# Final output stage: last token tile finished and stored in four column quarters over two DMA queues

A Trainium2 kernel in raw Bass, reviewed for correctness before it was run.

## The reference

~~~python
import math
import jax, jax.numpy as jnp
from jax import lax
import numpy as np
D_MODEL = 1024
BATCH = 1
SEQ = 256
DEPTH = 2
N_EVEN = (DEPTH + 1) // 2
N_ODD = DEPTH // 2
D_A = D_MODEL // 2
A_CONV = 3
D_B = D_MODEL // 2
POOL_WINDOWS = (2, 4, 8, 16)
POOL_GROUPS = len(POOL_WINDOWS)
POOL_GC = D_B // POOL_GROUPS
EV_IN = 3 * D_A + D_B
EV_MIX = D_A + D_B
D_C = D_MODEL // 2
HEAD_DIM = 64
H_C = D_C // HEAD_DIM
Q_BLOCK = 128
D_D = D_MODEL // 2
D_CONV = 31
OD_IN = 3 * D_C + H_C + 2 * D_D
OD_MIX = D_C + D_D
D_FF = int(math.ceil((8 * D_MODEL / 3) / 256) * 256)
ALPHA = (2.0 * DEPTH) ** 0.25
BETA = (8.0 * DEPTH) ** -0.25
LN_EPS = 1e-5
def layer_norm(x, g, b):
    x32 = x.astype(jnp.float32)
    mu = jnp.mean(x32, axis=-1, keepdims=True)
    var = jnp.mean(jnp.square(x32 - mu), axis=-1, keepdims=True)
    y = (x32 - mu) * lax.rsqrt(var + LN_EPS)
    return (y * g.astype(jnp.float32) + b.astype(jnp.float32)).astype(x.dtype)
def causal_dwconv(x, w):
    k = w.shape[0]
    return lax.conv_general_dilated(
        x, w[:, None, :].astype(x.dtype), window_strides=(1,), padding=[(k - 1, 0)],
        dimension_numbers=("NWC", "WIO", "NWC"), feature_group_count=x.shape[-1])
def short_gated_conv(p_a, conv_w):
    b_gate = p_a[..., :D_A]
    c_gate = p_a[..., D_A:2 * D_A]
    val = p_a[..., 2 * D_A:]
    return b_gate * causal_dwconv(c_gate * val, conv_w)
def multiscale_pool(u, w_grp, scale):
    bsz, s, _ = u.shape
    u32 = u.astype(jnp.float32).reshape(bsz, s, POOL_GROUPS, POOL_GC)
    cs = jnp.cumsum(u32, axis=1)
    pos = jnp.arange(s)
    pooled = []
    for g, win in enumerate(POOL_WINDOWS):
        c = cs[:, :, g]
        lagged = jnp.pad(c, ((0, 0), (win, 0), (0, 0)))[:, :s]
        cnt = jnp.minimum(pos + 1, win).astype(jnp.float32)[None, :, None]
        pooled.append((c - lagged) / cnt)
    pooled = (jnp.stack(pooled, axis=2) - u32).astype(u.dtype)
    y = jnp.einsum("bsgc,gcd->bsgd", pooled, w_grp).reshape(bsz, s, D_B)
    return y * scale
def forgetting_attention(q, k, v, log_f):
    s_len = q.shape[1]
    cum = jnp.cumsum(log_f.astype(jnp.float32), axis=1).transpose(0, 2, 1)
    scale = 1.0 / math.sqrt(HEAD_DIM)
    outs = []
    for blk in range(s_len // Q_BLOCK):
        q0, q1 = blk * Q_BLOCK, (blk + 1) * Q_BLOCK
        logits = jnp.einsum("bqhd,bkhd->bhqk", q[:, q0:q1], k[:, :q1]).astype(jnp.float32) * scale
        logits = logits + cum[:, :, q0:q1, None] - cum[:, :, None, :q1]
        mask = jnp.arange(q0, q1)[:, None] >= jnp.arange(q1)[None, :]
        logits = jnp.where(mask[None, None], logits, -1e30)
        probs = jax.nn.softmax(logits, axis=-1).astype(v.dtype)
        outs.append(jnp.einsum("bhqk,bkhd->bqhd", probs, v[:, :q1]))
    return jnp.concatenate(outs, axis=1)
def conformer_conv(p_d, dw_w, dw_b, cn_g, cn_b):
    h = p_d[..., :D_D] * jax.nn.sigmoid(p_d[..., D_D:])
    h = causal_dwconv(h, dw_w) + dw_b
    h = layer_norm(h, cn_g, cn_b)
    return jax.nn.silu(h)
def even_mixer(x, w_in, conv_w, pool_w, pool_scale, w_out):
    p = x @ w_in
    y_a = short_gated_conv(p[..., :3 * D_A], conv_w)
    y_b = multiscale_pool(p[..., 3 * D_A:], pool_w, pool_scale)
    return jnp.concatenate([y_a, y_b], axis=-1) @ w_out
def odd_mixer(x, w_in, forget_b, dw_w, dw_b, cn_g, cn_b, w_out):
    bsz, s, _ = x.shape
    p = x @ w_in
    q = p[..., :D_C].reshape(bsz, s, H_C, HEAD_DIM)
    k = p[..., D_C:2 * D_C].reshape(bsz, s, H_C, HEAD_DIM)
    v = p[..., 2 * D_C:3 * D_C].reshape(bsz, s, H_C, HEAD_DIM)
    log_f = jax.nn.log_sigmoid((p[..., 3 * D_C:3 * D_C + H_C] + forget_b).astype(jnp.float32))
    y_c = forgetting_attention(q, k, v, log_f).reshape(bsz, s, D_C)
    y_d = conformer_conv(p[..., 3 * D_C + H_C:], dw_w, dw_b, cn_g, cn_b)
    return jnp.concatenate([y_c, y_d], axis=-1) @ w_out
def swiglu(x, w_in, w_out):
    h = x @ w_in
    return (jax.nn.silu(h[..., :D_FF]) * h[..., D_FF:]) @ w_out
def first_inputs(seed: int = 0) -> dict:
    key = jax.random.key(seed)
    ks = jax.random.split(key, 24)
    f32 = jnp.float32
    nrm = lambda k, shape, s: jax.random.normal(k, shape, f32) * s
    x = jax.random.normal(ks[0], (BATCH, SEQ, D_MODEL), f32)
    ev_w_in = nrm(ks[1], (N_EVEN, D_MODEL, EV_IN), D_MODEL ** -0.5)
    ev_conv_w = nrm(ks[2], (N_EVEN, A_CONV, D_A), A_CONV ** -0.5)
    ev_pool_w = nrm(ks[3], (N_EVEN, POOL_GROUPS, POOL_GC, POOL_GC), POOL_GC ** -0.5)
    ev_pool_scale = 1.0 + nrm(ks[4], (N_EVEN, D_B), 0.1)
    ev_w_out = nrm(ks[5], (N_EVEN, EV_MIX, D_MODEL), EV_MIX ** -0.5 * BETA)
    col_scale = jnp.ones((OD_IN,), f32).at[2 * D_C:3 * D_C].set(BETA)
    od_w_in = nrm(ks[6], (N_ODD, D_MODEL, OD_IN), D_MODEL ** -0.5) * col_scale
    od_forget_b = jax.random.uniform(ks[7], (N_ODD, H_C), f32, 1.0, 4.0)
    od_dw_w = nrm(ks[8], (N_ODD, D_CONV, D_D), D_CONV ** -0.5)
    od_dw_b = nrm(ks[9], (N_ODD, D_D), 0.02)
    od_cn_g = 1.0 + nrm(ks[10], (N_ODD, D_D), 0.05)
    od_cn_b = nrm(ks[11], (N_ODD, D_D), 0.02)
    od_w_out = nrm(ks[12], (N_ODD, OD_MIX, D_MODEL), OD_MIX ** -0.5 * BETA)
    ln_mix_g = 1.0 + nrm(ks[13], (DEPTH, D_MODEL), 0.05)
    ln_mix_b = nrm(ks[14], (DEPTH, D_MODEL), 0.02)
    ln_ffn_g = 1.0 + nrm(ks[15], (DEPTH, D_MODEL), 0.05)
    ln_ffn_b = nrm(ks[16], (DEPTH, D_MODEL), 0.02)
    ffn_w_in = nrm(ks[17], (DEPTH, D_MODEL, 2 * D_FF), D_MODEL ** -0.5)
    ffn_w_out = nrm(ks[18], (DEPTH, D_FF, D_MODEL), D_FF ** -0.5 * BETA)
    return {"x": x, "ev_w_in": ev_w_in, "ev_conv_w": ev_conv_w, "ev_pool_w": ev_pool_w,
            "ev_pool_scale": ev_pool_scale, "ev_w_out": ev_w_out, "od_w_in": od_w_in,
            "od_forget_b": od_forget_b, "od_dw_w": od_dw_w, "od_dw_b": od_dw_b,
            "od_cn_g": od_cn_g, "od_cn_b": od_cn_b, "od_w_out": od_w_out,
            "ln_mix_g": ln_mix_g, "ln_mix_b": ln_mix_b, "ln_ffn_g": ln_ffn_g,
            "ln_ffn_b": ln_ffn_b, "ffn_w_in": ffn_w_in, "ffn_w_out": ffn_w_out}
def first_block(x, ev_w_in, ev_conv_w, ev_pool_w, ev_pool_scale, ev_w_out, od_w_in,
              od_forget_b, od_dw_w, od_dw_b, od_cn_g, od_cn_b, od_w_out,
              ln_mix_g, ln_mix_b, ln_ffn_g, ln_ffn_b, ffn_w_in, ffn_w_out):
    for layer in range(DEPTH):
        i = layer // 2
        if layer % 2 == 0:
            mix = even_mixer(x, ev_w_in[i], ev_conv_w[i], ev_pool_w[i], ev_pool_scale[i], ev_w_out[i])
        else:
            mix = odd_mixer(x, od_w_in[i], od_forget_b[i], od_dw_w[i], od_dw_b[i],
                            od_cn_g[i], od_cn_b[i], od_w_out[i])
        x = layer_norm(ALPHA * x + mix, ln_mix_g[layer], ln_mix_b[layer])
        x = layer_norm(ALPHA * x + swiglu(x, ffn_w_in[layer], ffn_w_out[layer]),
                       ln_ffn_g[layer], ln_ffn_b[layer])
    return x
ATTN_HEADS = 8
ATTN_WIDTH = ATTN_HEADS * HEAD_DIM
GLA_HEADS = 4
GLA_DK = 64
GLA_DV = 128
GLA_K_WIDTH = GLA_HEADS * GLA_DK
GLA_V_WIDTH = GLA_HEADS * GLA_DV
GLA_GATE_RANK = 16
GLA_TAU = 16.0
GLA_CHUNK = 64
MIX_WIDTH = ATTN_WIDTH + GLA_V_WIDTH
IN_WIDTH = 3 * ATTN_WIDTH + 2 * GLA_K_WIDTH + 2 * GLA_V_WIDTH + GLA_GATE_RANK
D_FF_2 = -(-8 * D_MODEL // (3 * 256)) * 256
ROPE_THETA = 500000.0
ROPE_DIM = HEAD_DIM // 4
DILATED_PATTERNS = ((128, 1), (512, 4), (2048, 16))
N_PATTERNS = len(DILATED_PATTERNS)
N_KEYS = DILATED_PATTERNS[0][0] // DILATED_PATTERNS[0][1] + 1
RMS_EPS = 1e-6
F32 = jnp.float32
def rmsnorm(x, g):
    xf = x.astype(F32)
    y = xf * lax.rsqrt(jnp.mean(xf * xf, axis=-1, keepdims=True) + RMS_EPS)
    return (y * g.astype(F32)).astype(x.dtype)
def rope_partial(x, pos):
    half = ROPE_DIM // 2
    inv = ROPE_THETA ** (-(jnp.arange(half, dtype=F32) * 2.0) / ROPE_DIM)
    ang = pos.astype(F32)[:, None] * inv[None, :]
    cos = jnp.cos(ang)[None, :, None, :]
    sin = jnp.sin(ang)[None, :, None, :]
    xr = x[..., :ROPE_DIM].astype(F32)
    x1, x2 = xr[..., :half], xr[..., half:]
    rot = jnp.concatenate([x1 * cos - x2 * sin, x2 * cos + x1 * sin], axis=-1).astype(x.dtype)
    return jnp.concatenate([rot, x[..., ROPE_DIM:]], axis=-1)
def dilated_attention(q, k, v):
    B, S, H, hd = q.shape
    nblk = S // Q_BLOCK
    dists = jnp.concatenate([d * jnp.arange(w // d + 1) for (w, d) in DILATED_PATTERNS])
    q_blocks = q.reshape(B, nblk, Q_BLOCK, H, hd).transpose(1, 0, 2, 3, 4)
    starts = jnp.arange(nblk) * Q_BLOCK
    scale = hd ** -0.5
    def block(args):
        q_blk, start = args
        pos = start + jnp.arange(Q_BLOCK)
        idx = pos[:, None] - dists[None, :]
        valid = idx >= 0
        idx_c = jnp.maximum(idx, 0)
        kg = jnp.take(k, idx_c, axis=1).astype(F32)
        vg = jnp.take(v, idx_c, axis=1).astype(F32)
        s = jnp.einsum('bqhd,bqnhd->bhqn', q_blk.astype(F32), kg) * scale
        s = jnp.where(valid[None, None], s, -jnp.inf)
        s = s.reshape(B, H, Q_BLOCK, N_PATTERNS, N_KEYS)
        lse = jax.nn.logsumexp(s, axis=-1, keepdims=True)
        p = jnp.exp(s - lse)
        o_pat = jnp.einsum('bhqpn,bqpnhd->bhqpd', p,
                           vg.reshape(B, Q_BLOCK, N_PATTERNS, N_KEYS, H, hd))
        w = jax.nn.softmax(lse, axis=-2)
        o = jnp.sum(w * o_pat, axis=-2)
        return o.transpose(0, 2, 1, 3).astype(q.dtype)
    out = lax.map(block, (q_blocks, starts))
    return out.transpose(1, 0, 2, 3, 4).reshape(B, S, H, hd)
def gla_chunked(q, k, v, g):
    B, S, H, dk = q.shape
    dv = v.shape[-1]
    C = GLA_CHUNK
    nc = S // C
    def chunks(t):
        return t.astype(F32).reshape(B, nc, C, H, t.shape[-1]).transpose(1, 0, 3, 2, 4)
    causal = jnp.tril(jnp.ones((C, C), dtype=bool))
    def step(state, inp):
        qc, kc, vc, gc = inp
        b = jnp.cumsum(gc, axis=-2)
        o_inter = jnp.einsum('bhtk,bhkv->bhtv', qc * jnp.exp(b), state)
        diff = b[:, :, :, None, :] - b[:, :, None, :, :]
        decay = jnp.exp(jnp.where(causal[None, None, :, :, None], diff, -jnp.inf))
        attn = jnp.einsum('bhtk,bhsk,bhtsk->bhts', qc, kc, decay)
        o_intra = jnp.einsum('bhts,bhsv->bhtv', attn, vc)
        b_last = b[:, :, -1:, :]
        state = jnp.exp(b_last[:, :, 0, :])[..., None] * state + \
            jnp.einsum('bhsk,bhsv->bhkv', kc * jnp.exp(b_last - b), vc)
        return state, o_intra + o_inter
    s0 = jnp.zeros((B, H, dk, dv), F32)
    _, o = lax.scan(step, s0, (chunks(q) * (dk ** -0.5), chunks(k), chunks(v), chunks(g)))
    return o.transpose(1, 0, 3, 2, 4).reshape(B, S, H, dv).astype(v.dtype)
def hybrid_mixer(h, w_in, gla_w_gate_up, gla_b_gate, gla_out_norm, attn_out_norm, w_out):
    B, S, _ = h.shape
    proj = h @ w_in
    cuts = [ATTN_WIDTH, 2 * ATTN_WIDTH, 3 * ATTN_WIDTH,
            3 * ATTN_WIDTH + GLA_K_WIDTH, 3 * ATTN_WIDTH + 2 * GLA_K_WIDTH,
            3 * ATTN_WIDTH + 2 * GLA_K_WIDTH + GLA_V_WIDTH,
            3 * ATTN_WIDTH + 2 * GLA_K_WIDTH + 2 * GLA_V_WIDTH]
    aq, ak, av, gq, gk, gv, gr, g_low = jnp.split(proj, cuts, axis=-1)
    pos = jnp.arange(S)
    aq = rope_partial(aq.reshape(B, S, ATTN_HEADS, HEAD_DIM), pos)
    ak = rope_partial(ak.reshape(B, S, ATTN_HEADS, HEAD_DIM), pos)
    av = av.reshape(B, S, ATTN_HEADS, HEAD_DIM)
    a_out = dilated_attention(aq, ak, av).reshape(B, S, ATTN_WIDTH)
    a_out = rmsnorm(a_out, attn_out_norm)
    z = g_low @ gla_w_gate_up + gla_b_gate
    log_alpha = jax.nn.log_sigmoid(z.astype(F32)) / GLA_TAU
    o = gla_chunked(gq.reshape(B, S, GLA_HEADS, GLA_DK),
                    gk.reshape(B, S, GLA_HEADS, GLA_DK),
                    gv.reshape(B, S, GLA_HEADS, GLA_DV),
                    log_alpha.reshape(B, S, GLA_HEADS, GLA_DK))
    o = rmsnorm(o, gla_out_norm.reshape(GLA_HEADS, GLA_DV)).reshape(B, S, GLA_V_WIDTH)
    g_out = o * jax.nn.silu(gr)
    mixed = jnp.concatenate([a_out, g_out], axis=-1)
    return mixed @ w_out
def swiglu_2(h, w_gate, w_up, w_down):
    return (jax.nn.silu(h @ w_gate) * (h @ w_up)) @ w_down
def second_inputs(seed: int = 0) -> dict:
    key = jax.random.key(seed)
    ks = jax.random.split(key, 16)
    L, D = DEPTH, D_MODEL
    def nrm(k, shape, fan_in):
        return jax.random.normal(k, shape, F32) * (fan_in ** -0.5)
    def gain(k, shape):
        return 1.0 + 0.05 * jax.random.normal(k, shape, F32)
    return {
        "x": jax.random.normal(ks[0], (BATCH, SEQ, D), F32),
        "mix_pre_norm": gain(ks[1], (L, D)),
        "mix_post_norm": gain(ks[2], (L, D)),
        "ffn_pre_norm": gain(ks[3], (L, D)),
        "ffn_post_norm": gain(ks[4], (L, D)),
        "w_in": nrm(ks[5], (L, D, IN_WIDTH), D),
        "gla_w_gate_up": nrm(ks[6], (L, GLA_GATE_RANK, GLA_K_WIDTH), GLA_GATE_RANK),
        "gla_b_gate": 0.1 * jax.random.normal(ks[7], (L, GLA_K_WIDTH), F32),
        "gla_out_norm": gain(ks[8], (L, GLA_V_WIDTH)),
        "attn_out_norm": gain(ks[9], (L, ATTN_WIDTH)),
        "w_out": nrm(ks[10], (L, MIX_WIDTH, D), MIX_WIDTH),
        "w_gate": nrm(ks[11], (L, D, D_FF_2), D),
        "w_up": nrm(ks[12], (L, D, D_FF_2), D),
        "w_down": nrm(ks[13], (L, D_FF_2, D), D_FF_2),
    }
def second_block(x, mix_pre_norm, mix_post_norm, ffn_pre_norm, ffn_post_norm, w_in,
              gla_w_gate_up, gla_b_gate, gla_out_norm, attn_out_norm, w_out,
              w_gate, w_up, w_down):
    h = x
    for l in range(DEPTH):
        m = hybrid_mixer(rmsnorm(h, mix_pre_norm[l]), w_in[l], gla_w_gate_up[l], gla_b_gate[l],
                         gla_out_norm[l], attn_out_norm[l], w_out[l])
        h = h + rmsnorm(m, mix_post_norm[l])
        f = swiglu_2(rmsnorm(h, ffn_pre_norm[l]), w_gate[l], w_up[l], w_down[l])
        h = h + rmsnorm(f, ffn_post_norm[l])
    return h
def setup_inputs(seed=0):
    out = dict(first_inputs(seed))
    for name, value in second_inputs(seed + 1).items():
        if name != "x":
            out[name + "_2"] = value
    return out
def reference(
    x, ev_w_in, ev_conv_w, ev_pool_w, ev_pool_scale, ev_w_out, od_w_in, od_forget_b, od_dw_w,
    od_dw_b, od_cn_g, od_cn_b, od_w_out, ln_mix_g, ln_mix_b, ln_ffn_g, ln_ffn_b, ffn_w_in,
    ffn_w_out, mix_pre_norm_2, mix_post_norm_2, ffn_pre_norm_2, ffn_post_norm_2, w_in_2,
    gla_w_gate_up_2, gla_b_gate_2, gla_out_norm_2, attn_out_norm_2, w_out_2, w_gate_2, w_up_2,
    w_down_2,
):
    x = first_block(
        x, ev_w_in, ev_conv_w, ev_pool_w, ev_pool_scale, ev_w_out, od_w_in, od_forget_b,
        od_dw_w, od_dw_b, od_cn_g, od_cn_b, od_w_out, ln_mix_g, ln_mix_b, ln_ffn_g, ln_ffn_b,
        ffn_w_in, ffn_w_out,
    )
    return second_block(
        x, mix_pre_norm_2, mix_post_norm_2, ffn_pre_norm_2, ffn_post_norm_2, w_in_2,
        gla_w_gate_up_2, gla_b_gate_2, gla_out_norm_2, attn_out_norm_2, w_out_2, w_gate_2,
        w_up_2, w_down_2,
    )
_drawn_inputs = setup_inputs
def setup_inputs(seed=0):
    import zlib
    import numpy as np
    out = dict(_drawn_inputs(seed))
    spreads = {}
    factors = {'od_cn_b': 3.993}
    for name, (base, spread) in spreads.items():
        noise = np.random.default_rng([zlib.crc32(name.encode()), seed]).standard_normal(out[name].shape)
        drawn = base * np.exp(spread * noise) if base else spread * noise
        out[name] = __import__('jax').numpy.asarray(drawn.astype(out[name].dtype))
    for name, factor in factors.items():
        out[name] = (out[name] * factor).astype(out[name].dtype)
    return out
~~~

## The kernel before

This version passed the check below.

Parts that the change does not touch are left out, as marked.

~~~python
from contextlib import ExitStack
import concourse.bass as bass
from concourse import mybir
ALU = mybir.AluOpType
ACT = mybir.ActivationFunctionType
AX_X = mybir.AxisListType.X
F32 = mybir.dt.float32
F32R = mybir.dt.float32r
I32 = mybir.dt.int32
P = 128
D = 1024
SEQ = 256
NT = SEQ // P
KD = D // P
CH = 512
D_FF = 2816
FC = 256
NC = D_FF // FC
KF = D_FF // P
HALF = D // 2
DEPTH = 2
ALPHA = (2.0 * DEPTH) ** 0.25
LN_EPS = 1e-5
RMS_EPS = 1e-6
HEADS = 8
HD = 64
SCALE = HD ** -0.5
MASKED = -1e30
TAPS = 31
QUADS = 8
ROPE_HALF = 8
ROPE_THETA = 500000.0
RANK = 16
GLA_H = 4
GLA_DK = 64
GLA_DV = 128
GLA_SCALE = GLA_DK ** -0.5
GLA_TAU = 16.0
DILATED = ((128, 1), (512, 4), (2048, 16))
WINDOWS = (2, 4, 8, 16)
PAD = 16
LAYERS = ("even", "odd", "hyb", "hyb")
EV_COLS = (512, 1024, 1536, 0)
OD_COLS = (1544, 2056, 0, 512, 1024)
HY_COLS = (1536, 0, 512, 2048, 2560, 1024)
COLS = (EV_COLS, OD_COLS, HY_COLS, HY_COLS)
OD_F = 1536
HY_LOW = 3072
GATES = 8
TINY = {1: (0, GATES), 2: (GATES, RANK), 3: (GATES + RANK, RANK)}
TINY_W = GATES + 2 * RANK
LEVELS = (128, 64, 32, 16, 8, 4, 2, 1)
C_IDENT = 0
C_ONE = C_IDENT + P
C_CAUSAL = C_ONE + 1
C_DIL = C_CAUSAL + P
C_COS = C_DIL + 3 * P
C_SIN = C_COS + NT * ROPE_HALF
C_LEVEL = C_SIN + NT * ROPE_HALF
C_POOL = C_LEVEL + (len(LEVELS) - 1) * P
C_EYE = C_POOL + len(WINDOWS) * PAD
N_CONST = C_EYE + 32
R_EVCONV, R_PSCALE, R_DW, R_DWB, R_CNG, R_CNB, R_GLAB = 0, 3, 4, 35, 36, 37, 38
N_ROWS = 39
PROW = 16 * 7
PARAMS = 16 * 9
N_W = 12
HALVED = 3
LOOP = 3
MOVE_AFTER = {3: NC - 4, 7: NC - 3, 11: NC - 2, 13: NC - 1}
def shape_constants():
# ... lines 72 to 96 left out
    c[:, C_EYE:C_EYE + 32] = np.tile(np.eye(32), (4, 1))
# ... lines 98 to 124 left out
def blocks_kernel(nc, a, out):
    ctx = ExitStack()
    with ctx:
# ... lines 128 to 144 left out
        rows, at_rows = place("rows", [P, 3, D], F32)
        nbuf, _ = place("nbuf", [P, D], F32)
        const, _ = place("const", [P, N_CONST], F32)
        pcol, _ = place("pcol", [P, 4, N_ROWS], F32)
# ... lines 149 to 163 left out
        Y_LO = KF - KD
# ... lines 165 to 174 left out
        N_PROBS = 4
# ... lines 176 to 178 left out
        cum_rows = nc.dram_tensor("cum_rows", (GATES, SEQ), F32, kind="Internal").ap()
# ... lines 180 to 189 left out
        PADT = TAPS - 1
        o_d1 = scratch("o_d1", [P, NT, CH], 3)
        o_d2 = scratch("o_d2", [P, NT, CH], 4)
        XW = SEQ + 4 * (QUADS - 1)
# ... lines 194 to 202 left out
        FIRST_QUADS, PAIR_QUADS = 4, 3
# ... lines 204 to 219 left out
        mv = stat[:, 24:28].rearrange("p (t s) -> p t s", t=NT)
        rstd = stat[:, 28:30]
        ssq = stat[:, 122:126].rearrange("p (t h) -> p t h", t=NT)
        ssq2 = stat[:, 32:34]
# ... lines 224 to 235 left out
        ps = ctx.enter_context(nc.psum_tensor("ps", [P, 8, CH], F32))
        acc, tb = ps[:, 0:4, :], ps[:, 4:8, :]
        IN_BANK = ((0, 2), (1, 3))
        EV_LAST = (6, 7)
        BY_CHANNEL = {0: (1, 2, 3)}
        FFN_BANK = ((0, 2), (6, 7), (1, 3))
        FFN_BUF = (0, 1, 0)
        NA = [len(c) for c in COLS]
# ... lines 244 to 250 left out
        U_END = u
# ... lines 252 to 256 left out
                return t + 1
            return 2 * (1 + sum(NA[1:l])) + (2 * t + c if c < 2 else 2 * c + t) + 1
        def in_bank(l, c):
            return EV_LAST if (l, c) == (0, 3) else IN_BANK[c % 2]
        def glu_at(l, c, t):
            if isinstance(c, int) and c < 2:
                return 2 * NC * l + 2 * t + c + 1
            return c * 2 + (2 * NC * l + t + 1)
        NB = 2 * len(LAYERS)
        is_ln = [LAYERS[k // 2] != "hyb" for k in range(NB)]
        pre = [k + 1 < NB and LAYERS[(k + 1) // 2] == "hyb" for k in range(NB)]
        def sem(name):
            return ctx.enter_context(nc.semaphore(name))
        every = list(range(len(LAYERS)))
        attn = [1, 2, 3]
        hyb = [2, 3]
        def stage(name, per, layers=None):
            return Stage(sem(name), per, every if layers is None else layers)
        raw_in = [sem(f"raw_in{i}") for i in range(N_W)]
        x_in = [[sem(f"x_in{t}_{h}") for h in range(2)] for t in range(NT)]
        const_in, prow_in, params_in, rows_in, out_done = sem("const_in"), sem("prow_in"), sem("params_in"), sem("rows_in"), sem("out_done")
        w_high, w_low, w_used = sem("w_high"), sem("w_low"), sem("w_used")
        left_in = [sem(f"left_in{u}") for u in range(HALVED)]
        left_high, left_low, grp_in, blank_set = sem("left_high"), sem("left_low"), sem("grp_in"), sem("blank_set")
        acc_done, last_half = sem("acc_done"), sem("last_half")
        a_out = sem("a_out")
        silu_done, glu_done = sem("silu_done"), sem("glu_done")
        h_turned, h_high, h_low = stage("h_turned", NC), stage("h_high", NC), stage("h_low", NC)
        bounds = list(range(NB))
        x_turned, x_high, x_low = (stage(n, 4, bounds) for n in ("x_turned", "x_high", "x_low"))
        acc_read = stage("acc_read", NT, bounds)
        spread = stage("spread", NT, [k for k in bounds if is_ln[k]])
        half_squared, half_gained, squared = (
            stage(n, NT, [k for k in bounds if not is_ln[k]]) for n in ("half_squared", "half_gained", "squared"))
        scaled = stage("scaled", NT, bounds)
        spread2 = stage("spread2", NT, [k for k in bounds if pre[k]])
        scaled2 = stage("scaled2", NT, [k for k in bounds if pre[k]])
        x_sum = stage("x_sum", NT, [k for k in bounds if pre[k]])
        x_ready = stage("x_ready", 2 * NT, bounds)
        act_step, dve_step, pool_step = sem("act_step"), sem("dve_step"), sem("pool_step")
        set_up, tiny_high, params_turned, params_out = sem("set_up"), sem("tiny_high"), sem("params_turned"), sem("params_out")
        tiny_done = sem("tiny_done")
        e_turned, e_act, e_dve = stage("e_turned", 4, [0]), stage("e_act", 4, [0]), stage("e_dve", 4, [0])
        e_pooled, e_high, e_low = stage("e_pooled", 1, [0]), stage("e_high", 6, [0]), stage("e_low", 6, [0])
        o_gated, o_turned, o_padded = stage("o_gated", 3, [1]), stage("o_turned", 3, [1]), stage("o_padded", 1, [1])
        o_fsum, o_fbiased, o_fcum = (stage(n, 1, [1]) for n in ("o_fsum", "o_fbiased", "o_fcum"))
        o_soft = stage("o_soft", 1, [1])
        cum_kept, cum_spread = sem("cum_kept"), sem("cum_spread")
        o_built, o_edged, o_quad = stage("o_built", 2, [1]), stage("o_edged", 2, [1]), stage("o_quad", 8, [1])
# ... lines 306 to 321 left out
        NL = len(LEVELS)
# ... lines 323 to 348 left out
            if not ffn:
                r += [(2, 0, a["attn_out_norm_2"][j]), (2, HALF, a["gla_out_norm_2"][j])]
            return r
        def rows_at(k):
            return 16 * sum(len(norm_rows(i)) for i in range(k + 1))
        def pre_row(k):
            return rows[:, 2 if is_ln[k] else 1, :]
        def heads(ap, n):
            return ap.rearrange("p (h d) -> p h d", h=n)
        def level_view(ap, m):
            return ap.rearrange("p b (j s m) -> p (b j) s m", s=2, m=m)
        def by_block(bank):
            return ps[:, bank, :].rearrange("p (b n) -> p b n", b=2)
        def blocks(bank):
            return by_block(4 + bank)
        def moved_at(l, c):
            r = c % LOOP
            return 64 * (len(range(r, NC, LOOP)) * l + c // LOOP + 1)
        def tile_done(eng, t, l, phase, c=0):
            if t == 0:
                eng.wait_ge(acc_done, acc_at(l, phase, c))
            else:
                last = {"A": U_A[l] + 3, "B": U_B[l] + KD - 1, "C": U_C[l] + 3, "D": U_D[l] + KF - 1}[phase]
                eng.wait_ge(w_used, c * 4 + (last + 1) if phase in "AC" else last + 1)
        def out_order(l):
            return range(KD) if LAYERS[l] == "odd" else (4, 5, 6, 7, 0, 1, 2, 3)
        def y_part(l, i):
            t = i % 2
            if LAYERS[l] == "hyb":
                return (4, t, 1 + 2 * t) if i < 2 else (0, t, 4 + t)
            return (0 if i < 2 else 4), t, 4 + t
        LEVEL_STEP = ((2, 1), (2, 3), (3, 0), (3, 2), (3, 3), (4, 1), (4, 2), (5, 0), (5, 2))
        LEVELS_AFTER = {1: (0, 1), 2: (2, 3, 4), 3: (5, 6), 4: (7,)}
        def p_out(l, h):
            return p_even if h % 2 == 0 else p_odd_a if LAYERS[l] == "odd" else p_odd_v
        def right(ap, m):
            return ap.rearrange("p (j s m) -> p j s m", s=2, m=m)[:, :, 1, :]
        def turn_after(k):
            return 5 if k % 2 and is_ln[k] and not pre[k] else 7
        def level_rows(h):
            return slice(GLA_DK * (h % 2), GLA_DK * (h % 2 + 1)), h // 2
        def kept_at(h, t):
            return 4 * (h % 2) + 2 * (h // 2) + t
        def far_at(h):
            return 2 * (h % 2) + h // 2
        prow_rows = (
            (R_EVCONV, a["ev_conv_w"][0]), (R_PSCALE, a["ev_pool_scale"]), (R_DW, a["od_dw_w"][0]), (R_DWB, a["od_dw_b"]),
            (R_CNG, a["od_cn_g"]), (R_CNB, a["od_cn_b"]), (R_GLAB, a["gla_b_gate_2"].rearrange("(o l) n -> o (l n)", o=1)))
        block = ctx.enter_context(nc.Block())
        @block.sync
        def _(sp):
            def load(v, left, right, split, whole=True, between=None):
                if not v.fresh:
                    sp.wait_ge(w_used, v.n - N_W + 1)
                dst = raw[:, v.slot, :].rearrange("p (i h n) -> p i h n", i=2, h=2) if split else raw[:, v.slot, :]
                sp.dma_start(dst[:, :, 0, :] if split else dst[:, 0:CH], left).then_inc(raw_in[v.slot] if whole else left_in[v.slot], 16)
                if between:
                    between()
                sp.dma_start(dst[:, :, 1, :] if split else dst[:, CH:2 * CH], right).then_inc(raw_in[v.slot], 16)
            def ffn_chunk(l, c, j, unit0):
                gate, up = w_ffn(l)
# ... lines 410 to 412 left out
            def move(l, c):
                r = c % LOOP
                sp.wait_ge(h_turned.sem, h_turned.at(l, c))
                if c >= LOOP:
                    sp.wait_ge(h_low.sem, h_low.at(l, c - LOOP))
                elif l > 0:
                    sp.wait_ge(h_low.sem, h_low.at(l - 1, NC - 1))
                for a in range(4):
                    sp.dma_start(moved[:, r, a, :, :].rearrange("p f j -> p (f j)"),
                                 turned[32 * a:32 * (a + 1), r, :, :, :, :].rearrange("p q b t j -> p q (b t j)")
                                 ).then_inc(moved_in[r], 16)
            def load_x(t, h):
                half = slice(CH * h, CH * (h + 1))
                sp.dma_start(x[:, t, half], a["x"][0, P * t:P * (t + 1), half]).then_inc(x_in[t][h], 16)
            sp.dma_start(ident, a["shape_consts"][:, C_IDENT:C_IDENT + P]).then_inc(const_in, 16)
            load_x(0, 0)
            for l in every:
                win = w_in(l).rearrange("(k p) n -> k p n", p=P)
                for c, col in enumerate(COLS[l]):
                    for q in range(4):
                        load(Unit(U_A[l] + 4 * c + q), win[2 * q, :, col:col + CH], win[2 * q + 1, :, col:col + CH], False,
                             l > 0 or c > 0 or q >= HALVED, (lambda: load_x(1, 0)) if (l, c, q) == (0, 0, 0) else None)
                        if (l, c, q) == (0, 0, 1):
                            load_x(0, 1)
                            load_x(1, 1)
                        if (l, c, q) == (0, 0, 3):
                            for row, src in prow_rows:
                                sp.dma_start(prow[row:row + src.shape[0], :], src).then_inc(prow_in, 16)
                wo = w_out(l).rearrange("(k p) n -> k p n", p=P)
                for i, k in enumerate(out_order(l)):
                    load(Unit(U_B[l] + i), wo[k, :, 0:CH], wo[k, :, CH:D], False)
                for c in range(NC):
                    ffn_chunk(l, c, 0, U_C[l] + 4 * c)
                    if c >= 4:
                        move(l, c - 4)
                wd = w_down(l).rearrange("(k q i) n -> k i q n", q=4, i=32)
                for k in range(KF):
                    load(Unit(U_D[l] + k), wd[k, :, :, 0:CH], wd[k, :, :, CH:D], False)
                    if k in MOVE_AFTER:
                        move(l, MOVE_AFTER[k])
            for t in range(NT):
                for h in range(2):
                    half = slice(CH * h, CH * (h + 1))
                    sp.wait_ge(x_ready.sem, x_ready.at(NB - 1, 2 * t + h))
                    sp.dma_start(out[0, P * t:P * (t + 1), half], x[:, t, half]).then_inc(out_done, 16)
            sp.wait_ge(out_done, 16 * 2 * NT)
        @block.tensor
        def _(pe):
            def three_passes(bank, hi, lo, v, part, first, last):
                wh, wl = w_hi[:, v.slot, part], w_lo[:, v.slot, part]
                nc.tensor.matmul(ps[:, bank, :], hi, wh, start=first, stop=False)
                nc.tensor.matmul(ps[:, bank, :], hi, wl, start=False, stop=False)
                return nc.tensor.matmul(ps[:, bank, :], lo, wh, start=False, stop=last)
            def in_unit(v, q, bank, t):
                tok = slice(P * t, P * (t + 1))
                for i in range(2):
                    k = 2 * q + i
                    mm = three_passes(bank, a_hi[:, k, tok], a_lo[:, k, tok], v,
                                      slice(CH * i, CH * (i + 1)), k == 0, k == KD - 1)
                return mm
            def rows_unit(v, hi, lo, first, last, tiles, halves=(0, 1)):
                pe.wait_ge(w_low, v.n + 1)
                for t in tiles:
                    tok = slice(P * t, P * (t + 1))
                    for h in halves:
                        mm = three_passes(2 * t + h, hi[:, tok], lo[:, tok], v, slice(CH * h, CH * (h + 1)), first, last)
                return mm
            def joint_chunk(units, c, banks, free_bank, hook):
                for t in range(NT):
                    free_bank(c, t)
                for q, v in enumerate(units):
                    pe.wait_ge(w_low, v.n + 1)
                    mm = in_unit(v, q, banks[0], 0)
                    if q == 3:
                        mm.then_inc(acc_done, 1)
                    in_unit(v, q, banks[1], 1).then_inc(w_used, 1)
                    hook(c, q)
            def channel_chunk(l, units, c, free_bank, hook):
                for half in range(2):
                    free_bank(c, half)
                for second in range(2):
                    for q, v in enumerate(units):
                        if not second:
                            pe.wait_ge(w_low, v.n + 1)
                        for half in range(2):
                            o = ps[:, in_bank(l, c)[half], SEQ * second:SEQ * (second + 1)]
                            b = 2 * half + second
                            for i in range(2):
                                k, part = 2 * q + i, slice(CH * i + P * b, CH * i + P * (b + 1))
# ... lines 502 to 504 left out
                                mm = nc.tensor.matmul(o, wh, a_lo[:, k, :], start=False, stop=(k == KD - 1))
                            if (second, q, half) == (1, 3, 0):
                                mm.then_inc(acc_done, 1)
                        if second:
                            mm.then_inc(w_used, 1)
                        if q % 2:
                            hook(c, 2 * second + q // 2)
            def spin(n):
                pe.wait_ge(blank_set, 1)
                for _ in range(n):
                    nc.tensor.matmul(acc[:, 3, 0:SEQ], nbuf[:, 0:P], nbuf[:, P:P + SEQ], start=True, stop=True)
            def half_unit(q, i, t):
                pe.wait_ge(w_low if i else left_low, q + 1)
# ... lines 518 to 531 left out
            def first_rows(hook):
# ... lines 533 to 553 left out
                pe.wait_ge(w_low, v.n + 1)
                in_unit(v, 3, IN_BANK[0][0], 0).then_inc(acc_done, 1)
                in_unit(v, 3, IN_BANK[0][1], 1).then_inc(w_used, 1)
                hook(0, 3)
            def first_chunks(l, phase, u0, banks, free_bank, hook):
                kk = 2 * l + (phase == "C")
                for t in range(NT):
                    for c in range(2):
                        free_bank(c, t)
                        for q in range(4):
# ... lines 564 to 572 left out
                            elif q == 3:
                                mm.then_inc(acc_done, 1)
                            if t == 1:
                                hook(c, q)
            def out_units(l, units, t, halves=(0, 1)):
                for i in units:
# ... lines 579 to 584 left out
                    elif i == KD - 1:
                        mm.then_inc(acc_done, 1)
            def down(l):
                joint = KF - KD
# ... lines 589 to 594 left out
                for t in range(NT - final):
                    for k in range(joint, KF):
# ... lines 597 to 603 left out
                        elif k == KF - 1:
                            mm.then_inc(acc_done, 1)
                if final:
                    for h in range(2):
# ... lines 608 to 611 left out
                        if h == 0:
                            mm.then_inc(last_half, 1)
            def turn_half(t, h):
                pe.wait_ge(const_in, 16)
# ... lines 616 to 619 left out
            def turn_x(kk, t):
                src = nbuf[:, :] if pre[kk - 1] else x[:, t, :]
                for h in range(2):
                    pe.wait_ge(x_ready.sem, x_ready.at(kk - 1, 2 * t + h))
                    for b in range(4):
                        tr = nc.tensor.transpose(tb[:, h, P * b:P * (b + 1)],
# ... lines 626 to 958 left out
        def _(act):
# ... lines 960 to 983 left out
            def load_rows(k):
                if k >= NB:
                    return
                if k:
                    act.wait_ge(x_ready.sem, x_ready.at(k - 1, 3))
                for slot, col, row in norm_rows(k):
                    if (k, slot) != (2, 1):
                        act.dma_start(rows[:, slot, col:col + row.shape[0]], row.partition_broadcast(P)).then_inc(rows_in, 16)
            def boundary(k, t):
# ... lines 993 to 1000 left out
                if not is_ln[k]:
                    if (k, t) == (NB - 1, 1):
                        act.wait_ge(last_half, 1)
                    else:
                        tile_done(act, t, l, "D" if ffn else "B")
                    nc.scalar.activation(squares[:, 0:CH], acc[:, 2 * t, :], ACT.Square, scale=D ** -0.5,
                                         accum_out=ssq[:, t, 0:1]).then_inc(half_squared.sem, 1)
                    if (k, t) == (NB - 1, 1):
                        tile_done(act, t, l, "D")
                    else:
# ... lines 1011 to 1021 left out
            def after_boundary(k, end):
                boundary(k, 0)
                feed(end + (4 if k == 0 else 5 if is_ln[k] and not pre[k] else 6))
                if k + 1 < NB:
                    x_split(k + 1, 0)
                feed(end + (8 if is_ln[k] and pre[k] else 7))
# ... lines 1028 to 1160 left out
            def linear_squares(l, t):
                act.wait_ge(g_done.sem, g_done.at(l, t))
                for h in range(GLA_H):
                    ins = nc.scalar.activation(nbuf[:, CH * t + P * h:CH * t + P * (h + 1)],
                                               acc[:, 1 + 2 * t, GLA_DV * h:GLA_DV * (h + 1)], ACT.Square,
                                               accum_out=g_ssq[:, t, h:h + 1])
# ... lines 1167 to 1285 left out
                feed(U_C[l] + N_W)
                silu_part(l, 1, 1, 0)
                silu_part(l, 0, 0, 1)
                feed(U_C[l] + 4 + N_W)
                silu_part(l, 1, 1, 1)
                feed(U_C[l] + 8 + N_W)
                load_rows(2 * l + 1)
                if l == 0:
                    act.dma_start(const[:, P:C_POOL], a["shape_consts"][:, P:C_POOL]).then_inc(const_in, 16)
                    act.dma_start(quads[:, :, :, :].rearrange("p b q g -> p (b q g)"), a["dw_quads"]).then_inc(quads_in, 16)
                with act.Fori(0, (NC - 2) // LOOP) as j:
                    for r in range(LOOP):
                        c = j * LOOP + (2 + r)
                        ffn_split(l, j * LOOP + r, r, j * 64 + moved_at(l, r))
                        for t in range(NT):
                            silu_part(l, c, (2 + r) % LOOP, t)
                        for q in range(4):
                            high(Unit(U_C[l] + 4 * (2 + r) + N_W + q, j))
                fed[0] += 4 * (NC - 2)
                ffn_split(l, NC - 2, (NC - 2) % LOOP, moved_at(l, NC - 2))
                feed(U_D[l] + 14)
                ffn_split(l, NC - 1, (NC - 1) % LOOP, moved_at(l, NC - 1))
                feed(U_D[l] + KF - KD + N_W)
                after_boundary(2 * l + 1, U_D[l] + KF)
        @block.vector
        def _(dve):
            chain = Chain(dve, dve_step)
            fed = [0]
            V = nc.vector
            def low(v):
                dve.wait_ge(w_high, v.n + 1)
                V.tensor_tensor(w_lo[:, v.slot, :], raw[:, v.slot, :], w_hi[:, v.slot, :].bitcast(F32), ALU.subtract).then_inc(w_low, 1)
            def feed(n):
                for u in range(fed[0], min(n, U_END)):
                    low(Unit(u))
                fed[0] = max(fed[0], min(n, U_END))
            def half_low(u, i):
                dve.wait_ge(w_high if i else left_high, u + 1)
                cols = slice(CH * i, CH * (i + 1))
                V.tensor_tensor(w_lo[:, u, cols], raw[:, u, cols], w_hi[:, u, cols].bitcast(F32),
                                ALU.subtract).then_inc(w_low if i else left_low, 1)
            def first_split(t, h):
                dve.wait_ge(x_high.sem, 2 * h + t + 1)
                part = slice(4 * h, 4 * h + 4), slice(P * t, P * (t + 1))
                V.tensor_tensor(a_lo[:, part[0], part[1]], tb[:, 2 * h + t, :].rearrange("p (b n) -> p b n", b=4),
                                a_hi[:, part[0], part[1]].bitcast(F32), ALU.subtract).then_inc(x_low.sem, 1)
            def x_split(kk, t):
                for h in range(2):
                    dve.wait_ge(x_high.sem, x_high.at(kk, 2 * t + h))
# ... lines 1335 to 1337 left out
            def boundary(k, t, first=0, second=0):
                l, ffn = divmod(k, 2)
                xt = x[:, t, :]
                dve.wait_ge(rows_in, rows_at(k))
                if (k, t) == (NB - 1, 1):
                    dve.wait_ge(half_squared.sem, half_squared.at(k, t))
                else:
                    tile_done(dve, t, l, "D" if ffn else "B")
                if is_ln[k]:
                    for h in range(2):
                        xh = x[:, t, CH * h:CH * (h + 1)]
                        ins = V.scalar_tensor_tensor(xh, xh, ALPHA, acc[:, 2 * t + h, :], ALU.mult, ALU.add)
                        if h == 0:
                            chain.step(ins)
# ... lines 1352 to 1360 left out
                    dve.wait_ge(spread.sem, spread.at(k, t))
                    chain.step(V.scalar_tensor_tensor(xt, xt, mv[:, t, 0:1], rows[:, 0, :], ALU.subtract, ALU.mult))
                    chain.settle()
                    if k == 0 or (pre[k] and t == 1):
                        feed(first)
                    dve.wait_ge(scaled.sem, scaled.at(k, t))
                    for h in range(2):
                        part = slice(CH * h, CH * (h + 1))
                        ins = V.scalar_tensor_tensor(xt[:, part], xt[:, part], rstd[:, t:t + 1], rows[:, 1, part], ALU.mult, ALU.add)
                        if not pre[k]:
                            ins.then_inc(x_ready.sem, 1)
                        elif h == 0:
                            chain.step(ins)
                    if pre[k]:
                        chain.settle()
                else:
                    if t == 1 and k + 1 < NB:
                        dve.wait_ge(x_turned.sem, x_turned.at(k + 1, 1))
                    if (k, t) == (NB - 1, 1):
                        V.tensor_tensor(nbuf[:, 0:CH], acc[:, 2 * t, :], rows[:, 0, 0:CH], ALU.mult).then_inc(half_gained.sem, 1)
                        dve.wait_ge(half_gained.sem, half_gained.at(k, t))
                        dve.wait_ge(squared.sem, squared.at(k, t))
                        V.tensor_tensor(nbuf[:, CH:D], acc[:, 2 * t + 1, :], rows[:, 0, CH:D], ALU.mult).then_inc(acc_read.sem, 1)
                    else:
                        V.tensor_tensor(nbuf[:, CH:D], acc[:, 2 * t + 1, :], rows[:, 0, CH:D], ALU.mult).then_inc(half_gained.sem, 1)
                        dve.wait_ge(half_squared.sem, half_squared.at(k, t))
                        V.tensor_tensor(nbuf[:, 0:CH], acc[:, 2 * t, :], rows[:, 0, 0:CH], ALU.mult).then_inc(acc_read.sem, 1)
                    dve.wait_ge(acc_read.sem, acc_read.at(k, t))
                    dve.wait_ge(scaled.sem, scaled.at(k, t))
                    if k == NB - 1:
                        for h in range(2):
                            part = slice(CH * h, CH * (h + 1))
                            V.scalar_tensor_tensor(xt[:, part], nbuf[:, part], rstd[:, t:t + 1], xt[:, part], ALU.mult,
                                                   ALU.add).then_inc(x_ready.sem, 1)
                        dve.wait_ge(x_ready.sem, x_ready.at(k, 2 * t + 1))
                        return
                    ins = V.scalar_tensor_tensor(xt, nbuf[:, :], rstd[:, t:t + 1], xt, ALU.mult, ALU.add)
                if not pre[k]:
                    dve.wait_ge(x_ready.sem, x_ready.at(k, 2 * t + 1))
                else:
                    ins.then_inc(x_sum.sem, 1)
                    dve.wait_ge(x_sum.sem, x_sum.at(k, t))
                    if is_ln[k] and t == 1:
                        dve.wait_ge(x_turned.sem, x_turned.at(k + 1, 1))
                    if t == 0:
                        chain.step(V.tensor_tensor(nbuf[:, :], xt, pre_row(k), ALU.mult))
                        chain.settle()
                    else:
                        feed(second)
                    dve.wait_ge(scaled2.sem, scaled2.at(k, t))
                    for h in range(2):
                        part = slice(CH * h, CH * (h + 1))
                        if t == 0:
                            V.tensor_scalar(nbuf[:, part], nbuf[:, part], rstd2[:, t:t + 1], None, ALU.mult).then_inc(x_ready.sem, 1)
                        else:
                            V.scalar_tensor_tensor(nbuf[:, part], xt[:, part], rstd2[:, t:t + 1], pre_row(k)[:, part], ALU.mult,
                                                   ALU.mult).then_inc(x_ready.sem, 1)
            def after_boundary(k, end):
                boundary(k, 0, end + 2)
                feed(end + (4 if k == 0 else 5 if is_ln[k] else 6))
                if k + 1 < NB:
                    x_split(k + 1, 0)
                if is_ln[k]:
# ... lines 1424 to 1426 left out
            def even_step(c):
                if c == 1:
# ... lines 1429 to 1433 left out
                    for tap in range(3):
                        chain.settle()
                        for b in range(4):
# ... lines 1437 to 1439 left out
                            else:
                                chain.step(V.scalar_tensor_tensor(e_y[:, b, tap:], e_m[:, b, 0:SEQ - tap], w, e_y[:, b, tap:],
                                                                  ALU.mult, ALU.add))
                if c == 2:
                    chain.step(V.memset(e_u[:, :, 0:PAD], 0.0))
# ... lines 1445 to 1447 left out
                    W = PAD + SEQ
                    chain.step(V.tensor_tensor(e_sA[:, :, 1:W], e_u[:, :, 1:W], e_u[:, :, 0:W - 1], ALU.add))
                    chain.settle()
                    chain.step(V.tensor_tensor(e_sB[:, 1:4, 3:W], e_sA[:, 1:4, 3:W], e_sA[:, 1:4, 1:W - 2], ALU.add))
                    chain.settle()
                    chain.step(V.tensor_tensor(e_sA[:, 2:4, 7:W], e_sB[:, 2:4, 7:W], e_sB[:, 2:4, 3:W - 4], ALU.add))
                    chain.settle()
                    chain.step(V.tensor_tensor(e_sB[:, 3, 15:W], e_sA[:, 3, 15:W], e_sA[:, 3, 7:W - 8], ALU.add))
                    chain.settle()
                    dve.wait_ge(const_in, 16 * 2)
# ... lines 1458 to 1489 left out
            def convolve(n):
                for _ in range(min(n, len(taps))):
                    k, b = taps.pop(0)
                    w, src = pcol[:, b, R_DW + k:R_DW + k + 1], o_pad[:, b, k:k + SEQ]
                    if k == 0:
                        ins = V.tensor_scalar(o_acc[b][:, :], src, w, pcol[:, b, R_DWB:R_DWB + 1], ALU.mult, ALU.add)
                    else:
                        chain.settle(tap_step[b])
                        ins = V.scalar_tensor_tensor(o_acc[b][:, :], src, w, o_acc[b][:, :], ALU.mult, ALU.add)
                    if taps:
                        tap_step[b] = chain.step(ins)
# ... lines 1501 to 1519 left out
            def odd_step(c, end):
                if c == 1:
# ... lines 1522 to 1536 left out
                    ones = const[0:GATES, C_ONE:C_ONE + 1].broadcast_to([GATES, SEQ])
                    V.tensor_tensor_scan(o_f[:, 1, :], ones, o_f[:, 0, :], 0.0, ALU.mult, ALU.add).then_inc(o_fcum.sem, 1)
                    dve.wait_ge(o_turned.sem, o_turned.at(1, 0))
                    dve.wait_ge(o_gated.sem, o_gated.at(1, 2))
# ... lines 1541 to 1553 left out
                if c == 3:
                    convolve(4)
                    dve.wait_ge(cum_spread, 16)
                    causal = const[:, C_CAUSAL:C_CAUSAL + P].unsqueeze(1).broadcast_to([P, HEADS, P])
                    chain.step(V.tensor_tensor(o_bias[:, :, 0:P], o_bias[:, :, P:2 * P], causal, ALU.add))
                    chain.step(V.tensor_tensor(o_bias[:, :, 2 * P:3 * P], o_bias[:, :, 2 * P:3 * P], causal, ALU.add))
                    edges(1)
                    feed(end)
# ... lines 1562 to 1585 left out
            def rope(l):
# ... lines 1587 to 1590 left out
                def table(at):
                    return const[:, at:at + NT * ROPE_HALF].rearrange("p (t d) -> p t d", t=NT).unsqueeze(2).broadcast_to(full)
                prod = nbuf[:, :].rearrange("p (i t h d) -> p i t h d", i=4, t=NT, h=2 * HEADS)
                for i, (u, at) in enumerate(((x1, C_COS), (x2, C_SIN), (x2, C_COS), (x1, C_SIN))):
                    chain.step(V.tensor_tensor(prod[:, i], u, table(at), ALU.mult))
                chain.settle()
                chain.step(V.tensor_tensor(x1, prod[:, 0], prod[:, 1], ALU.subtract))
                V.tensor_tensor(x2, prod[:, 2], prod[:, 3], ALU.add).then_inc(roped.sem, 1)
            def hyb_step(l, c, end):
                if c == 1:
# ... lines 1601 to 1605 left out
                    for b in range(2):
                        chain.step(V.tensor_tensor_scan(g_b[:, b, :], ones, g_z[:, b, :], 0.0, ALU.mult, ALU.add))
                    chain.settle()
                if c == 1:
# ... lines 1610 to 1686 left out
            def head_lows(l, h):
# ... lines 1688 to 1691 left out
                for t, part in enumerate((slice(0, P), slice(P, 3 * P))):
                    bias = o_bias[:, h, part] if LAYERS[l] == "odd" else const[:, C_DIL + part.start:C_DIL + part.stop]
                    ins = V.tensor_tensor_reduce(probs[:, at, part], tb[:, h % 2, part], bias, 1.0, -3.0 * MASKED, ALU.add, ALU.min,
                                                 low_of[:, at, t:t + 1])
                    if t == 0:
# ... lines 1697 to 1751 left out
            def ffn_split(l, c, r):
# ... lines 1753 to 1756 left out
                V.tensor_tensor(lo, src, hi.bitcast(F32), ALU.subtract).then_inc(h_low.sem, 1)
            V.memset(nbuf[:, 0:P + SEQ], 0.0).then_inc(blank_set, 1)
            first_split(0, 0)
            half_low(0, 0)
# ... lines 1761 to 1820 left out
        def _(pool):
# ... lines 1822 to 1842 left out
            def boundary(k):
                for t in range(NT):
# ... lines 1845 to 1848 left out
                    else:
                        pool.wait_ge(squared.sem, squared.at(k, t))
                        chain.step(nc.gpsimd.tensor_scalar(rstd[:, one], ssq[:, t, 0:1], ssq[:, t, 1:2], RMS_EPS, ALU.add, ALU.add))
                        chain.settle()
                        nc.gpsimd.tensor_tensor(rstd[:, one], rstd[:, one], minus_half[:, 0:1], ALU.pow).then_inc(scaled.sem, 1)
                    if pre[k]:
                        pool.wait_ge(spread2.sem, spread2.at(k, t))
# ... lines 1856 to 1870 left out
INPUTS = (
# ... lines 1872 to 1877 left out
def kernel(**inputs):
# ... lines 1879 to 1885 left out
    aps = {name: nc.dram_tensor(name, v.shape, mybir.dt.from_np(v.dtype), kind="ExternalInput").ap() for name, v in arrays.items()}
    out = nc.dram_tensor("out", (1, SEQ, D), F32, kind="ExternalOutput").ap()
# ... lines 1888 to 1891 left out
~~~

## The change

The end of the kernel is a serial tail: the last residual update of token tile 1, then its stores. The change cuts that update into four 256-column pieces, each of which raises a new semaphore `last_x`, so that a store can begin as soon as its quarter is ready. Quarters 0 and 2 are stored from the sync queue and quarters 1 and 3 from the scalar queue, which overlaps the issue cost. Tile 0 keeps its two half stores, and `out_done` now counts six stores.

~~~diff
--- before.py
+++ after.py
@@ -277,9 +277,9 @@
         const_in, prow_in, params_in, rows_in, out_done = sem("const_in"), sem("prow_in"), sem("params_in"), sem("rows_in"), sem("out_done")
         w_high, w_low, w_used = sem("w_high"), sem("w_low"), sem("w_used")
         left_in = [sem(f"left_in{u}") for u in range(HALVED)]
         left_high, left_low, grp_in, blank_set = sem("left_high"), sem("left_low"), sem("grp_in"), sem("blank_set")
-        acc_done, last_half = sem("acc_done"), sem("last_half")
+        acc_done, last_half, last_x = sem("acc_done"), sem("last_half"), sem("last_x")
         a_out = sem("a_out")
         silu_done, glu_done = sem("silu_done"), sem("glu_done")
         h_turned, h_high, h_low = stage("h_turned", NC), stage("h_high", NC), stage("h_low", NC)
         bounds = list(range(NB))
@@ -369,8 +369,10 @@
                 eng.wait_ge(acc_done, acc_at(l, phase, c))
             else:
                 last = {"A": U_A[l] + 3, "B": U_B[l] + KD - 1, "C": U_C[l] + 3, "D": U_D[l] + KF - 1}[phase]
                 eng.wait_ge(w_used, c * 4 + (last + 1) if phase in "AC" else last + 1)
+        def quarter(i):
+            return slice(i * (D // 4), (i + 1) * (D // 4))
         def out_order(l):
             return range(KD) if LAYERS[l] == "odd" else (4, 5, 6, 7, 0, 1, 2, 3)
         def y_part(l, i):
             t = i % 2
@@ -449,14 +451,16 @@
                 for k in range(KF):
                     load(Unit(U_D[l] + k), wd[k, :, :, 0:CH], wd[k, :, :, CH:D], False)
                     if k in MOVE_AFTER:
                         move(l, MOVE_AFTER[k])
-            for t in range(NT):
-                for h in range(2):
-                    half = slice(CH * h, CH * (h + 1))
-                    sp.wait_ge(x_ready.sem, x_ready.at(NB - 1, 2 * t + h))
-                    sp.dma_start(out[0, P * t:P * (t + 1), half], x[:, t, half]).then_inc(out_done, 16)
-            sp.wait_ge(out_done, 16 * 2 * NT)
+            for h in range(2):
+                half = slice(CH * h, CH * (h + 1))
+                sp.wait_ge(x_ready.sem, x_ready.at(NB - 1, h))
+                sp.dma_start(out[0, 0:P, half], x[:, 0, half]).then_inc(out_done, 16)
+            for i in (0, 2):
+                sp.wait_ge(last_x, i + 1)
+                sp.dma_start(out[0, P:2 * P, quarter(i)], x[:, 1, quarter(i)]).then_inc(out_done, 16)
+            sp.wait_ge(out_done, 16 * (2 + 4))
         @block.tensor
         def _(pe):
             def three_passes(bank, hi, lo, v, part, first, last):
                 wh, wl = w_hi[:, v.slot, part], w_lo[:, v.slot, part]
@@ -1306,8 +1310,11 @@
                 feed(U_D[l] + 14)
                 ffn_split(l, NC - 1, (NC - 1) % LOOP, moved_at(l, NC - 1))
                 feed(U_D[l] + KF - KD + N_W)
                 after_boundary(2 * l + 1, U_D[l] + KF)
+            for i in (1, 3):
+                act.wait_ge(last_x, i + 1)
+                act.dma_start(out[0, P:2 * P, quarter(i)], x[:, 1, quarter(i)]).then_inc(out_done, 16)
         @block.vector
         def _(dve):
             chain = Chain(dve, dve_step)
             fed = [0]
@@ -1386,8 +1393,13 @@
                         dve.wait_ge(half_squared.sem, half_squared.at(k, t))
                         V.tensor_tensor(nbuf[:, 0:CH], acc[:, 2 * t, :], rows[:, 0, 0:CH], ALU.mult).then_inc(acc_read.sem, 1)
                     dve.wait_ge(acc_read.sem, acc_read.at(k, t))
                     dve.wait_ge(scaled.sem, scaled.at(k, t))
+                    if (k, t) == (NB - 1, 1):
+                        for i in range(4):
+                            V.scalar_tensor_tensor(xt[:, quarter(i)], nbuf[:, quarter(i)], rstd[:, t:t + 1], xt[:, quarter(i)],
+                                                   ALU.mult, ALU.add).then_inc(last_x, 1)
+                        return
                     if k == NB - 1:
                         for h in range(2):
                             part = slice(CH * h, CH * (h + 1))
                             V.scalar_tensor_tensor(xt[:, part], nbuf[:, part], rstd[:, t:t + 1], xt[:, part], ALU.mult,
~~~

## The check

The check is the build for the chip, then a run in the instruction-level simulator with its race detector on. The run must end, and the outputs must be finite and agree with the reference within bounds. The ways it can end:

A. it passes
B. a data race: two accesses to the same memory (SBUF, PSUM or DRAM) that nothing orders, a PSUM bank conflict among them
C. a semaphore race: a wait that different increments can meet, or an increment or clear that is not ordered with a wait and can change what the wait sees
D. deadlock or hang: instructions wait on each other for ever, whether the build finds the cycle, the simulator stops, or the run times out
E. NaN or inf turns up in an output or on the way
F. wrong values: finite, but they differ from the reference by more than the check allows
G. a read of memory that was never written or still holds another tile's data, or an access out of bounds
H. the build refuses the kernel: no space, an operand or instruction that the hardware rules do not allow, or a check of the builder such as low-precision accumulation
I. the chip stops the program with an error

## The review, before the run

**Stores against the vector writes (x[:, 1, :]).** The vector engine writes `xt[:, quarter(i)]` in order i = 0..3, each with `.then_inc(last_x, 1)`. Sync waits `last_x` at 1 and 3 and stores quarters 0 and 2. Scalar waits at 2 and 4 and stores quarters 1 and 3. All increments come from one in-order engine, so value i+1 means that quarter i is written. While a store reads quarter i, the engine writes only later, disjoint columns. The old halves had the same pattern.

**Inputs of the four updates.**
- `nbuf[:, 0:CH]` is ordered by `dve.wait_ge(half_gained.sem, ...)`.
- `nbuf[:, CH:D]` is ordered by the `acc_read` wait.
- `rstd` is ordered by the `scaled` wait.

All three waits stand before the new branch. Each quarter reads and writes the same columns of `xt` with equal access patterns, and nothing writes `nbuf` or `rstd` afterwards. Tile 0's reads of `nbuf` finish before tile 1 overwrites it, because the tile 0 path still ends with the wait on `x_ready.at(k, 2 * t + 1)`.

**Lost x_ready increments.** Tile 1 of boundary NB-1 = 7 no longer raises `x_ready`, so indices 2 and 3 of that boundary are never reached.
- Sync now asks only for `x_ready.at(NB - 1, h)` with h in 0, 1, which tile 0 still raises.
- The vector wait on index 3 is skipped by the new `return`.
- `load_rows(k)` returns for k >= NB, so its largest wait is boundary 6.
- `turn_x(kk, t)` waits on boundary kk-1, and no boundary 8 exists.
- The shown part of the pool's `boundary` waits on `squared` and `spread2`, not on `x_ready`.

A left-out line that waits on these two values would hang, but nothing shown suggests one.

**out_done.** Sync issues 2 + 2 stores and scalar issues 2, each worth 16, so the total is 96. The only wait is `16 * (2 + 4)` = 96, so it can pass only when all six stores have landed. Increments from two queues in any order do no harm because no wait sits at a partial value. `const_in` already takes increments from both queues. Scalar need not wait for its own stores, since sync does.

**Deadlock.** The new scalar loop is indented outside the layer loop, so it runs once, after `after_boundary(7, ...)`. By then scalar has issued both squares. The chain is squares, pool `scaled`, vector `last_x`, then the stores. Vector needs nothing from scalar's new code. Sync's order is tile 0, `last_x` 1, `last_x` 3, which matches the production order.

**Coverage and shapes.** `quarter(i)` gives 0:256, 256:512, 512:768 and 768:1024. Rows 0..127 are stored by halves and rows 128..255 by quarters, so every output element is written exactly once. Concurrent stores from the two queues touch disjoint DRAM bytes, 1 KiB runs in each row. The source and destination shapes are both [128, 256] float32.

**Operand rules.** The instruction is the same `scalar_tensor_tensor` with a [128, 1] scalar, only narrower. All SBUF operands start at partition 0. Stores issued from scalar go by the hardware DMA path, which scalar already uses for `rows` and `const`. No PSUM access changes.

**Semaphore budget.** One is added. The Trainium skill's main page gives 256 per core. The listing shows roughly 80, with more in the omitted lines, so one extra should fit.

**Numerics.** The arithmetic per element is unchanged.

**End of program.** Vector no longer waits for its last write, but scalar's wait at 4 and sync's wait at 96 cover it.

**Least trusted place.** The dropped `x_ready` increments deserve the least trust, because part of the waiting code is not shown. The next is a local name in a hidden section that shadows `quarter` or `out`. The visible code closes the rest.

Chances: A 95%, B 1%, C 1%, D 1%, E 0%, F 0.5%, G 0.5%, H 1%, I 0%.

Forecast: A.

## The result

The version passed the check. It also gave the right result on a Trainium2 chip.

## An earlier try

An earlier version of this change failed with a data race:

~~~text
PsumBankConflict: PSUM bank conflict (core 0): Activation READ(ps) and the earlier DVE READ(ps) both use PSUM bank 3, partitions 0-31, and nothing orders them: the earlier instruction is DVE instruction #1147 and engine Activation is only synchronized with DVE instructions through #1142. Two engines may not access one 2048-byte PSUM bank within the same 32-partition quadrant at the same time, reads included and whether or not their bytes overlap (here partitions 0-127 on DVE and 0-127 on Activation): the bank is one single-ported RAM per partition and the hardware does not arbitrate. On trn2 the NEFF runs to completion and NRT reports TRAINIUM_NC_ERROR_TYPE_PSUM_COLLISION (NRT_EXEC_COMPLETED_WITH_ERR, code 1004), a colliding read can return corrupted data and a colliding Activation or DVE write is mostly dropped; measured for every pairing of a PE write, an Activation read or write and a DVE read or write in one block, clean across quadrants and across banks. Order the two with a semaphore wait, or put them on different banks. (neuron-cc's scheduler fences such pairs, in a pass concourse does not run; Tile serializes the accesses to each PSUM bank.)
[cut]
~~~

From that version to this one:

~~~diff
--- before.py
+++ after.py
@@ -1380,19 +1380,19 @@
                             chain.step(ins)
                     if pre[k]:
                         chain.settle()
                 else:
                     if t == 1 and k + 1 < NB:
                         dve.wait_ge(x_turned.sem, x_turned.at(k + 1, 1))
                     if (k, t) == (NB - 1, 1):
                         V.tensor_tensor(nbuf[:, 0:CH], acc[:, 2 * t, :], rows[:, 0, 0:CH], ALU.mult).then_inc(half_gained.sem, 1)
                         dve.wait_ge(half_gained.sem, half_gained.at(k, t))
-                        tile_done(dve, t, l, "D")
+                        dve.wait_ge(squared.sem, squared.at(k, t))
                         V.tensor_tensor(nbuf[:, CH:D], acc[:, 2 * t + 1, :], rows[:, 0, CH:D], ALU.mult).then_inc(acc_read.sem, 1)
                     else:
                         V.tensor_tensor(nbuf[:, CH:D], acc[:, 2 * t + 1, :], rows[:, 0, CH:D], ALU.mult).then_inc(half_gained.sem, 1)
                         dve.wait_ge(half_squared.sem, half_squared.at(k, t))
                         V.tensor_tensor(nbuf[:, 0:CH], acc[:, 2 * t, :], rows[:, 0, 0:CH], ALU.mult).then_inc(acc_read.sem, 1)
                     dve.wait_ge(acc_read.sem, acc_read.at(k, t))
                     dve.wait_ge(scaled.sem, scaled.at(k, t))
                     if (k, t) == (NB - 1, 1):
                         for i in range(4):
~~~

## Which parts matter

Each of these was run through the same check:

- the change without its part at lines 453 to 458 (from `for t in range(NT):`) of the kernel before: deadlocked ("DeadlockException: Deadlock detected! / simulate(): machine quiescent with 5 timeline(s) still parked — deadlock: /   core 0 I-11701: parked on SemWait { wait: SyncWait { sync_type: semaphore, id: 97, ant_name: Some("barrier_Pool_Activation_PE_DVE_SP_release"), wait_mode: sem_ge_imm, wait_value: Some(1), wait_reg: None }, receive_overhead_ns: 4 }")
- the change without its part at lines 1310 to 1310 (from `@block.vector`) of the kernel before: deadlocked ("DeadlockException: Deadlock detected! / simulate(): machine quiescent with 5 timeline(s) still parked — deadlock: /   core 0 I-11691: parked on SemWait { wait: SyncWait { sync_type: semaphore, id: 120, ant_name: Some("out_done"), wait_mode: sem_ge_imm, wait_value: Some(96), wait_reg: None }, receive_overhead_ns: 0 }")

## Why

**PSUM bank 3 at the last boundary.** `acc` is banks 0 to 3, so for tile 1 `acc[:, 2 * t + 1, :]` is bank 3. The scalar engine squares that bank and the vector engine multiplies it by the norm row. Both are reads, and both need the bank alone.

This version keeps the passing kernel's line `dve.wait_ge(squared.sem, squared.at(k, t))` before the vector's read, so the scalar square comes first. The increment of `squared` stands in omitted lines. The pool, however, reads both `ssq` columns after the same semaphore, so it must cover both squares.

The earlier try had `tile_done(dve, t, l, "D")` in that place. That call waits on `w_used`, which says only that the tensor engine is finished. Both readers were then free at once, and the simulator reported "Activation READ(ps) and the earlier DVE READ(ps) both use PSUM bank 3". The one-line difference between that try and this version decides the point. The PSUM page of the Trainium skill counts two reads on one bank and quadrant as a collision.

**The increments that disappeared.** The new branch returns before the code that raised `x_ready` for tile 1 of boundary 7. The `Stage` class is omitted. If `at` counts positions from one with four per boundary, the vector engine stops at 4 × 7 + 2 = 30, and the old sync loop would ask for 31 and 32. The rewritten loop asks only for `x_ready.at(NB - 1, h)` with h 0 and 1, which tile 0 raises.

The run that kept the old sync loop deadlocked. In code order, sync stands at its final stores after the last load, and the vector's early `return` stands ahead of the only printed increments that could release it. Sync waits for something nobody will raise. The printed line shows an engine at the closing barrier. That sync is the cause is inferred from the counts.

**Six stores, one total.** Sync issues two half stores and two quarter stores, and scalar issues two quarter stores: 6 × 16 = 96, matching `sp.wait_ge(out_done, 16 * (2 + 4))`. Without the scalar loop only 64 can arrive, and that run parked on `out_done` with "wait_value: Some(96)". Sync is at its last line and the missing 32 belong to scalar's removed stores. The wait is safe with two queues because it asks for the full total. By the DMA page of the Trainium skill, intermediate values do not say which bytes have landed.

**Quarter stores against quarter writes.** One in-order engine raises `last_x` once per piece. Stores wait at `i + 1`: 1 and 3 on sync, 2 and 4 on scalar. Waiting at `i` would let a store read a quarter still being written (not run).

**Place of the scalar loop.** It is indented outside the layer loop. Inside it, scalar would wait in its first trip for `last_x`, while the vector raises that only at boundary 7, which itself needs scalar's later squares. That would hang (not run).

**Not settled.** No run left out the vector part alone. The omitted lines are vouched for only by the pass and by the chip result. No timing is shown, so whether the quarters shorten the tail is open.

## On a chip

The version also gave the right result on a Trainium2 chip, so correctness there has that result behind it. Nothing shown settles whether four pieces over two queues are faster on the chip, nor how often the chip run was repeated.

## The review in hindsight

The forecast was right. Two steps decided it: the list of every visible user of the lost `x_ready` values, and the sum 2 + 2 + 2 stores at 16 each against the single wait at 96. The run without the scalar loop parked on `out_done` at 96. The run with the old sync loop also hung, and that it hung on the lost `x_ready` values, the place named as least trusted, is inferred.

PSUM was closed with "No PSUM access changes." That is true of the diff, and since the kernel before passed and the diff leaves the waits in front of those reads alone, it was enough for the forecast. The review did not name the line that keeps bank 3 safe at the last boundary. It lists the waits on `half_gained`, `acc_read` and `scaled` for SBUF inputs and passes over `squared`. The earlier try failed on precisely that wait. Reading the branch and asking which wait follows scalar's read of bank 3, as opposed to the tensor engine's last write, would have shown why that line may not be replaced.

## What to carry to other kernels

When a change replaces the instruction that raised a semaphore, list every wait on the values that are no longer reached, and move those waits in the same change. When stores are split over queues and are in flight together on one semaphore, recount the completion total and wait for the whole of it. Where two engines read one PSUM bank in the same 32-partition quadrant, a wait on the tensor engine's finish frees both of them at once, so one reader must wait for the other.
